# A change to a kernel

A Trainium2 kernel in Tile for eight cores. Each change is traced through the code before it is run; then its result is given, and at the end why.

## The inputs

From the reference program:

~~~python
D_MODEL = 1024
BATCH = 1
SEQ = 2048
DEPTH = 1
CHUNK = 64
N_PREV_CHUNKS = 8
BAND = N_PREV_CHUNKS + 1
D_MIX = D_MODEL
HEAD_DIM = 64
ATTN_WIDTH = D_MIX // 2
N_ATTN_HEADS = ATTN_WIDTH // HEAD_DIM
CONV_WIDTH = D_MIX // 4
CONV_K = 3
POOL_WIDTH = D_MIX - ATTN_WIDTH - CONV_WIDTH
POOL_WINDOWS = (2, 4, 8, 16)
N_POOL_GROUPS = len(POOL_WINDOWS)
POOL_GROUP = POOL_WIDTH // N_POOL_GROUPS
REL_CLIP = 128
D_IN = 3 * ATTN_WIDTH + 3 * CONV_WIDTH + POOL_WIDTH
D_FF = 4 * D_MODEL
EPS = 1e-6
NEG_INF = -1e30
kernel_name = "hybrid_chunked_attn_conv_pool_trunk"
_drawn_inputs = setup_float32
def setup_float32(seed: int = 0) -> dict:
    key = jax.random.key(0)
    ks = jax.random.split(key, 13)
    f32 = jnp.float32
    L = DEPTH
    x = jax.random.normal(ks[0], (BATCH, SEQ, D_MODEL), f32)
    norm1_g = 1.0 + 0.05 * jax.random.normal(ks[1], (L, D_MODEL), f32)
    w_in = jax.random.normal(ks[2], (L, D_MODEL, D_IN), f32) * D_MODEL ** -0.5
    q_norm_g = 1.0 + 0.05 * jax.random.normal(ks[3], (L, HEAD_DIM), f32)
    k_norm_g = 1.0 + 0.05 * jax.random.normal(ks[4], (L, HEAD_DIM), f32)
    rel_bias = 0.1 * jax.random.normal(ks[5], (L, N_ATTN_HEADS, 2 * REL_CLIP + 1), f32)
    conv_w = jax.random.normal(ks[6], (L, CONV_K, CONV_WIDTH), f32) * CONV_K ** -0.5
    pool_w = jax.random.normal(ks[7], (L, N_POOL_GROUPS, POOL_GROUP, POOL_GROUP), f32) * POOL_GROUP ** -0.5
    pool_scale = 0.5 + 0.1 * jax.random.normal(ks[8], (L, POOL_WIDTH), f32)
    w_out = jax.random.normal(ks[9], (L, D_MIX, D_MODEL), f32) * D_MIX ** -0.5
    norm2_g = 1.0 + 0.05 * jax.random.normal(ks[10], (L, D_MODEL), f32)
    w_mlp1 = jax.random.normal(ks[11], (L, D_MODEL, D_FF), f32) * D_MODEL ** -0.5
    w_mlp2 = jax.random.normal(ks[12], (L, D_FF, D_MODEL), f32) * D_FF ** -0.5
    return {"x": x, "norm1_g": norm1_g, "w_in": w_in, "q_norm_g": q_norm_g,
            "k_norm_g": k_norm_g, "rel_bias": rel_bias, "conv_w": conv_w,
            "pool_w": pool_w, "pool_scale": pool_scale, "w_out": w_out,
            "norm2_g": norm2_g, "w_mlp1": w_mlp1, "w_mlp2": w_mlp2}
def setup_float32(seed=0):
    import zlib
    import numpy as np
    out = dict(_drawn_inputs(seed))
    spreads = {}
    factors = {'q_norm_g': 8.0, 'k_norm_g': 8.0, 'rel_bias': 8.0}
    for name, (base, spread) in spreads.items():
        noise = np.random.default_rng([zlib.crc32(name.encode()), seed]).standard_normal(out[name].shape)
        drawn = base * np.exp(spread * noise) if base else spread * noise
        out[name] = __import__('jax').numpy.asarray(drawn.astype(out[name].dtype))
    for name, factor in factors.items():
        out[name] = (out[name] * factor).astype(out[name].dtype)
    return out
def setup_inputs():
    return {k: jnp.asarray(v).astype(jnp.bfloat16) for k, v in setup_float32(0).items()}
~~~

## The kernel

This version passes the check below.

~~~python
from contextlib import ExitStack
import numpy as np
import concourse.bass as bass
import concourse.tile as tile
from concourse import mybir
from concourse.libnrt import (
    PhysicalAddress,
    get_dma_mask_from_physical,
    logical_to_physical_core_id,
)
from concourse.masks import make_identity
BF = mybir.dt.bfloat16
F32 = mybir.dt.float32
ACT = mybir.ActivationFunctionType
ALU = mybir.AluOpType
POOL = mybir.EngineType.Pool
NCORE = 8
S = 2048
D = 1024
T = S // NCORE
NH = 8
DFF = 4096
EPS = 1e-6
NEG = -1e30
GROUPS = [list(range(8))]
def input_shard_spec():
    return {"x": (None, ("core_a", "core_b", "hbm"), None)}
def core_table():
    tab = np.zeros((NCORE, 128, 36), np.float32)
    tab[:, :, 0:32] = 1.0
    for t in range(2):
        for half in range(2):
            w = (2, 4, 8, 16)[2 * t + half]
            for pos in range(16):
                tab[0, 64 * half : 64 * half + 64, t * 16 + pos] = w / min(pos + 1, w)
    for r in range(NCORE):
        for hb in range(4):
            tab[r, :, 32 + hb] = 0.0 if 2 * r + hb >= 4 else NEG
    return tab
def routes(arm):
    rank = arm.logical % NCORE
    base = arm.logical - rank
    def to(q):
        dst = logical_to_physical_core_id(base + q, arm.node_id_4, trn_type="TRN2")
        return PhysicalAddress.from_phys(dst), get_dma_mask_from_physical(arm.pa.phys, dst)
    def lanes(q):
        src = logical_to_physical_core_id(base + q, arm.node_id_4, trn_type="TRN2")
        return get_dma_mask_from_physical(src, arm.pa.phys).bit_count()
    return rank, to, lanes
def kernel(tc, ins, outs):
    nc = tc.nc
    V, A, G, PE, SP = nc.vector, nc.scalar, nc.gpsimd, nc.tensor, nc.sync
    x_d = ins["x"][0]
    w_in, w_out = ins["w_in"][0], ins["w_out"][0]
    w1, w2 = ins["w_mlp1"][0], ins["w_mlp2"][0]
    out_d = outs[0][0]
    table = nc.inline_tensor(core_table(), name="core_table")
    with ExitStack() as es:
        const = es.enter_context(tc.tile_pool(name="const", bufs=1))
        wp = es.enter_context(tc.tile_pool(name="wp", bufs=11))
        act = es.enter_context(tc.tile_pool(name="act", bufs=1))
        tmp = es.enter_context(tc.tile_pool(name="tmp", bufs=2))
        psum = es.enter_context(
            tc.tile_pool(name="psum", bufs=1, space=bass.MemoryType.PSUM)
        )
        dram = es.enter_context(
            tc.tile_pool(name="dram", bufs=1, space=bass.MemoryType.DRAM)
        )
        es.enter_context(
            tc.manual_schedule(
                engines={
                    mybir.EngineType.PE, mybir.EngineType.Activation,
                    mybir.EngineType.DVE, POOL,
                }
            )
        )
        def mm_tile():
            return psum.tile([128, 512], F32, tag="mm", bufs=2, name="mm")
        def s_tile():
            return psum.tile([128, 1024], F32, tag="S", bufs=2, name="sps")
        def pt_tile():
            return psum.tile([128, 8, 128], BF, tag="PT", bufs=2, name="ptp")
        def pt32_tile():
            return psum.tile([128, 512], F32, tag="PT", bufs=2, name="pt32")
        xs = act.tile([128, 2, D], BF, name="xs")
        for t in range(2):
            SP.dma_start(out=xs[:, t, :], in_=x_d[t * 128 : (t + 1) * 128, :])
        loads = []
        def behind(dma, ins, why):
            tc.add_manual_dep(
                dma.ins, ins.ins.name,
                mybir.DependencyInfo(
                    mybir.DependencyClass.Sync, mybir.DependencyReason.DATA
                ),
                reason=why,
            )
        def load(dma):
            if len(loads) >= 3:
                behind(dma, loads[-3], "a short DMA queue for small transfers")
            loads.append(dma)
            return dma
        def win_chunk(w, c, name):
            t = wp.tile([128, 8, 256], BF, tag="w", name=name)
            return t, load(SP.dma_start(
                out=t[:],
                in_=w[:, c * 256 : (c + 1) * 256].rearrange("(k p) c -> p k c", p=128),
            ))
        def wide_chunk(w, c, kh, name):
            t = wp.tile([128, 4, 512], BF, tag="w", name=name)
            return t, load(SP.dma_start(
                out=t[:],
                in_=w[kh * 512 : (kh + 1) * 512, c * 512 : (c + 1) * 512].rearrange(
                    "(k p) c -> p k c", p=128
                ),
            ))
        cst = const.tile([32, 128], BF, name="cst")
        C_G1, C_G2, C_CW, C_PS = 0, 8, 16, 22
        V.memset(cst[:].bitcast(F32), 0.0)
        A.dma_start(
            out=cst[0:8, :], in_=ins["norm1_g"][0].rearrange("(k p) -> k p", p=128)
        )
        rb = const.tile([8, 257], BF, name="rb")
        A.dma_start(out=rb[:], in_=ins["rel_bias"][0])
        wide = {}
        for c in (1, 2, 0):
            for kh in range(2):
                wide[c, kh] = wide_chunk(w_in, c, kh, "win")[0]
        win = {}
        for c in (7, 9):
            win[c] = win_chunk(w_in, c, "win")[0]
        epst = const.tile([128, 2], F32, name="epst")
        V.memset(epst[:], EPS)
        warm = const.tile([128, 512], BF, name="warm")
        V.memset(warm[:].bitcast(F32), 0.0)
        A.activation(out=epst[:, 1:2], in_=epst[:, 0:1], func=ACT.Sqrt)
        ident = const.tile([128, 128], BF, name="ident")
        make_identity(nc, ident[:])
        for _ in range(6):
            ps = mm_tile()
            PE.matmul(ps[:], lhsT=warm[:, 0:128], rhs=warm[:], start=True, stop=True)
        rv = const.tile([8, 384], BF, name="rv")
        V.memset(rv[:, 383:384], 0.0)
        V.tensor_copy(out=rv[:, 0:127], in_=rb[:, 256:257].to_broadcast([8, 127]))
        V.tensor_copy(out=rv[:, 127:383], in_=rb[:, 256:0:-1])
        rvd = dram.tile([8, 384], BF, name="rvd")
        rap = rvd[:]
        rev = const.tile([128, 8, 256], BF, name="rev")
        G.dma_start(out=rvd[:], in_=rv[:])
        pid = nc.gpsimd.partition_id()
        tab = const.tile([128, 36], F32, name="tab")
        G.dma_start(
            out=tab[:],
            in_=table[bass.ds(pid, 1), :, :].rearrange("o p c -> (o p) c"),
        )
        kHalo = act.tile([128, 2, 4, 256], BF, name="kHalo")
        vh = act.tile([128, 2, 2, 512], BF, name="vh")
        uzh = act.tile([128, 36], F32, name="uzh")
        G.memset(kHalo[:].bitcast(F32), 0.0)
        G.memset(vh[:].bitcast(F32), 0.0)
        G.memset(uzh[:], 0.0)
        col1 = tc.collective(
            replica_groups=GROUPS, sems=3, alternate_barrier_sems=True,
            shared_outs=[kHalo[:], vh[:], uzh[:]],
        )
        c1 = col1.__enter__()
        cT = const.tile([128, 32], F32, name="cT")
        hT = act.tile([128, 8, T], BF, name="hT")
        ctp = mm_tile()
        PE.matmul(ctp[:, 0:8], lhsT=cst[0:8, :], rhs=ident[0:8, 0:8], start=True, stop=True)
        V.tensor_copy(out=cT[:, 0:8], in_=ctp[:, 0:8])
        ss = act.tile([128, 2], F32, name="ss")
        for t in range(2):
            junk = tmp.tile([128, D], BF, name="junk", bufs=1)
            A.activation(
                out=junk[:], in_=xs[:, t, :], func=ACT.Square, accum_out=ss[:, t : t + 1]
            )
            for kh in range(2):
                tp = pt_tile()
                for k in range(4):
                    kk = 4 * kh + k
                    PE.transpose(
                        tp[:, k, :], xs[:, t, kk * 128 : (kk + 1) * 128], ident[:]
                    )
                V.tensor_tensor(
                    out=hT[:, 4 * kh : 4 * kh + 4, t * 128 : (t + 1) * 128],
                    in0=tp[:, 0:4, :],
                    in1=cT[:, 4 * kh : 4 * kh + 4].unsqueeze(2).to_broadcast([128, 4, 128]),
                    op=ALU.mult,
                )
        rbc = const.tile([128, 8, 1], BF, name="rbc")
        A.dma_start(
            out=rbc[:],
            in_=ins["rel_bias"][0][:, 256:257].partition_broadcast(128),
        )
        gqk = const.tile([128, 2, 64], BF, name="gqk")
        for i, name in enumerate(("q_norm_g", "k_norm_g")):
            A.dma_start(out=gqk[:, i, :], in_=ins[name][0].partition_broadcast(128))
        A.dma_start(
            out=cst[8:16, :], in_=ins["norm2_g"][0].rearrange("(k p) -> k p", p=128)
        )
        A.dma_start(
            out=cst[16:22, :], in_=ins["conv_w"][0].rearrange("i (k p) -> (i k) p", p=128)
        )
        A.dma_start(
            out=cst[22:24, :], in_=ins["pool_scale"][0].rearrange("(k p) -> k p", p=128)
        )
        A.dma_start(
            out=rev[:],
            in_=bass.AP(rap.tensor, rap.offset, [[1, 128], [384, 8], [1, 256]]),
        )
        for _ in range(2):
            ps = mm_tile()
            PE.matmul(ps[:], lhsT=warm[:, 0:128], rhs=warm[:], start=True, stop=True)
        ms = act.tile([128, 2], F32, name="ms")
        V.tensor_scalar(
            out=ms[:], in0=ss[:], scalar1=1.0 / D, scalar2=EPS, op0=ALU.mult, op1=ALU.add
        )
        ems = act.tile([128, 2], F32, name="ems")
        V.tensor_scalar(out=ems[:], in0=ms[:], scalar1=EPS, scalar2=None, op0=ALU.mult)
        rp = act.tile([128, 2, 2], F32, name="rp")
        V.reciprocal(out=rp[:, 0, :], in_=ms[:])
        A.activation(out=rp[:, 1, :], in_=rp[:, 0, :], func=ACT.Sqrt)
        qz = act.tile([128, 2, 4, 256], BF, name="qz")
        V.memset(qz[0:64, 1].bitcast(F32), 0.0)
        V.memset(qz[64:128, 0].bitcast(F32), 0.0)
        ones = const.tile([128, 128], BF, name="ones")
        V.memset(ones[:], 1.0)
        bt = act.tile([128, 2, 8, 640], BF, tag="bt_ft", name="bt")
        def two(ap):
            return ap.rearrange("p (a t) -> p a t", a=2)
        iw = const.tile([128, 2], F32, name="iw")
        for t in range(2):
            for hf in range(2):
                V.memset(
                    iw[64 * hf : 64 * hf + 64, t : t + 1], 1.0 / (2, 4, 8, 16)[2 * t + hf]
                )
        G.tensor_tensor(
            out=two(tab[:, 0:32]), in0=two(tab[:, 0:32]),
            in1=iw[:].unsqueeze(2).to_broadcast([128, 2, 16]), op=ALU.mult,
        )
        flip = const.tile([128, 128], BF, name="flip")
        G.memset(flip[:], 0.0)
        G.affine_select(
            out=flip[:], in_=flip[:], compare_op=ALU.not_equal, fill=1.0, base=-127,
            pattern=[[1, 128]], channel_multiplier=1,
        )
        pw = const.tile([128, 2, 128], BF, name="pw")
        G.memset(pw[:].bitcast(F32), 0.0)
        for hf in range(2):
            lo = 64 * hf
            G.dma_start(
                out=pw[lo : lo + 64, :, lo : lo + 64],
                in_=ins["pool_w"][0].rearrange("(a b) c d -> b c a d", b=2)[hf],
            )
        mk = const.tile([128, 2, 384], BF, name="mk")
        for t in range(2):
            G.tensor_copy(
                out=mk[:, t, :].rearrange("p (b j) -> p b j", b=3),
                in_=tab[:, 32 + t : 35 + t].unsqueeze(2).to_broadcast([128, 3, 128]),
            )
            G.memset(mk[64:128, t, 0:64], NEG)
        G.memset(rev[64:128, :, 192:256], NEG)
        def rows_proj(dst, t, c, ks=range(8)):
            for k in ks:
                PE.matmul(
                    dst, lhsT=hT[:, k, t * 128 : (t + 1) * 128],
                    rhs=wide[c, k // 4][:, k % 4, :], start=(k == 0), stop=(k == 7),
                )
        def heads(ap):
            return ap.rearrange("p (h c) -> p h c", h=8)
        def head_sq(ps):
            sq = tmp.tile([128, 512], F32, tag="sq", name="sq")
            A.activation(out=sq[:], in_=ps, func=ACT.Square)
            return sq
        def head_norm(ps, t, gain, sq, between=lambda: None):
            src = ps
            if gain is not None:
                gp = tmp.tile([128, 512], F32, name="gp")
                V.tensor_tensor(
                    out=heads(gp[:]), in0=heads(ps),
                    in1=gain[:].to_broadcast([128, 8, 64]), op=ALU.mult,
                )
                src = gp[:]
            hs = tmp.tile([128, 8], F32, name="hs")
            V.tensor_reduce(
                out=hs[:], in_=heads(sq[:]), axis=mybir.AxisListType.X, op=ALU.add
            )
            V.tensor_scalar(
                out=hs[:], in0=hs[:], scalar1=1.0 / 64, scalar2=ems[:, t : t + 1],
                op0=ALU.mult, op1=ALU.add,
            )
            hi = tmp.tile([128, 8], F32, name="hi")
            V.reciprocal(out=hi[:], in_=hs[:])
            between()
            hr = tmp.tile([128, 8, 1], F32, name="hr")
            A.activation(out=hr[:, :, 0], in_=hi[:], func=ACT.Sqrt)
            nm = tmp.tile([128, 512], BF, name="nm")
            V.tensor_tensor(
                out=heads(nm[:]), in0=heads(src), in1=hr[:].to_broadcast([128, 8, 64]),
                op=ALU.mult,
            )
            return nm
        def flip4(nm):
            tp = pt_tile()
            for e in range(4):
                PE.transpose(tp[:, e, :], nm[:, e * 128 : (e + 1) * 128], ident[:])
            return tp
        kT = act.tile([128, 4, 256], BF, name="kT")
        vN = act.tile([128, 2, 512], BF, name="vN")
        kn = []
        kps = [s_tile() for _ in range(2)]
        for ks in (range(4), range(4, 8)):
            for t in range(2):
                rows_proj(kps[t][:, 0:512], t, 1, ks)
        for t in range(2):
            ps = kps[t]
            kn.append(head_norm(ps[:, 0:512], t, None, head_sq(ps[:, 0:512])))
        vps = [mm_tile() for _ in range(2)]
        def k_T(t):
            tp = flip4(kn[t])
            A.copy(out=kT[:, :, t * 128 : (t + 1) * 128], in_=tp[:, 0:4, :])
        def v_out(t):
            V.tensor_scalar(
                out=vN[:, t, :], in0=vps[t][:], scalar1=rp[:, 1, t : t + 1], scalar2=None,
                op0=ALU.mult,
            )
        rows_proj(vps[0][:], 0, 2)
        v_out(0)
        rows_proj(vps[1][:], 1, 2, range(4))
        k_T(0)
        rows_proj(vps[1][:], 1, 2, range(4, 8))
        qps = [s_tile()]
        rows_proj(qps[0][:, 0:512], 0, 0, range(2))
        k_T(1)
        v_out(1)
        def halo_send(dst, src, sem):
            for arm in tc.SwitchCoreId([POOL], n=256):
                rank, to, lanes = routes(arm)
                for step in (1, 2):
                    if rank + step < NCORE:
                        pa, mask = to(rank + step)
                        c1.remote_dma(
                            dst[:, 2 - step], src[:], remote_sem=sem,
                            pid=pa.pnc, routing_id=pa.rid, dma_engine_mask=mask,
                        )
                if rank == NCORE - 1 and dst is kHalo:
                    c1.wait_entry_barrier(synchronizes=[kHalo[:]])
        def halo_wait(dst, sem):
            for arm in tc.SwitchCoreId([POOL], n=256):
                rank, to, lanes = routes(arm)
                n = sum(lanes(rank - s) for s in (1, 2) if rank >= s)
                if n:
                    c1.wait_inc(sem, n, acquire=[dst[:]])
        rps = act.tile([128, 2, 4], BF, name="rps")
        rpf = rp[:].rearrange("p a t -> p (a t)")
        V.tensor_copy(out=rps[:, 0, :], in_=rpf)
        V.tensor_tensor(out=rps[:, 1, :], in0=rpf, in1=rps[:, 0, :], op=ALU.subtract)
        halo_send(kHalo, kT, c1.sems[0])
        dg = act.tile([128, 2, 4, 128], BF, name="dg")
        for part in range(2):
            G.tensor_tensor(
                out=dg[:, part], in0=ident[:].unsqueeze(1).to_broadcast([128, 4, 128]),
                in1=rps[:, part, :].unsqueeze(2).to_broadcast([128, 4, 128]), op=ALU.mult,
            )
        gq = const.tile([128, 1, 64], F32, name="gq")
        V.scalar_tensor_tensor(
            out=gq[:, 0, :], in0=gqk[:, 0, :], scalar=0.125, in1=gqk[:, 1, :],
            op0=ALU.mult, op1=ALU.mult,
        )
        rbf = const.tile([128, 8], F32, name="rbf")
        V.tensor_copy(out=rbf[:], in_=rbc[:, :, 0])
        def bt0_far(h):
            return V.tensor_scalar(
                out=bt[:, 0, h, 0:384], in0=mk[:, 0, :], scalar1=rbf[:, h : h + 1],
                scalar2=None, op0=ALU.add,
            )
        def bt1_far(h0, h1):
            G.tensor_tensor(
                out=bt[:, 1, h0:h1, 0:384],
                in0=mk[:, 1:2, :].to_broadcast([128, h1 - h0, 384]),
                in1=rbc[:, h0:h1].to_broadcast([128, h1 - h0, 384]), op=ALU.add,
            )
        bt1_far(0, 4)
        halo_wait(kHalo, c1.sems[0])
        halo_send(vh, vN, c1.sems[2])
        bt1_far(4, 8)
        for h in range(6):
            far = bt0_far(h)
        for c in (8, 6):
            win[c], d_ = win_chunk(w_in, c, "win")
            behind(d_, far, "weights behind the K exchange")
        def bias_near(i):
            ps = pt32_tile()
            PE.matmul(
                ps[:], lhsT=flip[:],
                rhs=rev[:, 2 * i : 2 * i + 2, :].rearrange("p h j -> p (h j)"),
                start=True, stop=True,
            )
            A.copy(
                out=bt[:, 1, 2 * i : 2 * i + 2, 384:640],
                in_=ps[:].rearrange("p (h j) -> p h j", h=2),
            )
        Rb = act.tile([128, 2, 256], F32, name="Rb")
        def norm_cols():
            ctp = mm_tile()
            PE.matmul(
                ctp[:, 0:24], lhsT=cst[0:32, :], rhs=ident[0:32, 8:32], start=True, stop=True
            )
            A.copy(out=cT[:, 8:32], in_=ctp[:, 0:24])
        def norm_rows():
            msp = mm_tile()
            for part in range(2):
                PE.matmul(
                    msp[:], lhsT=ones[:], rhs=dg[:, part].rearrange("p a t -> p (a t)"),
                    start=(part == 0), stop=(part == 1),
                )
            A.copy(out=Rb[:].rearrange("p a t -> p (a t)"), in_=msp[:])
        qn = []
        for t in range(2):
            if t:
                qps.append(s_tile())
            rows_proj(qps[t][:, 0:512], t, 0, range(0 if t else 2, 8))
            qsq = head_sq(qps[t][:, 0:512])
            for i in (2 * t, 2 * t + 1):
                bias_near(i)
            if t == 0:
                norm_cols()
                qn.append(head_norm(qps[0][:, 0:512], 0, gq, qsq, lambda: bt0_far(6)))
        norm_rows()
        def q_T(t):
            tp = flip4(qn[t])
            for hf in range(2):
                lo, hi = 64 * hf, 64 * hf + 64
                A.copy(
                    out=qz[lo:hi, hf, :, t * 128 : (t + 1) * 128], in_=tp[lo:hi, 0:4, :]
                )
        halo_wait(vh, c1.sems[2])
        mixT = act.tile([128, 8, T], BF, name="mixT")
        r2b = Rb[:, 0:1, :].to_broadcast([128, 2, 256])
        r1b = Rb[:, 1:2, :].to_broadcast([128, 2, 256])
        gcs = act.tile([128, 512], F32, name="gcs")
        gbs = act.tile([128, 512], F32, name="gbs")
        zt = act.tile([128, 2, 2 + T], F32, name="zt")
        ut = act.tile([128, 2, 16 + T], F32, name="ut")
        uzo = act.tile([128, 36], F32, name="uzo")
        conv_y = act.tile([128, 2, T], F32, name="conv_y")
        gts = {}
        def gate_mm(c, ns):
            if 0 in ns:
                gts[c] = gts[{6: 9, 8: 7}[c]] if c in (6, 8) else mm_tile()
            gps = gts[c]
            for n in ns:
                j, k = n // 8, n % 8
                PE.matmul(
                    gps[:, j * 256 : (j + 1) * 256],
                    lhsT=win[c][:, k, j * 128 : (j + 1) * 128], rhs=hT[:, k, :],
                    start=(k == 0), stop=(k == 7),
                )
        def gate7_out():
            V.tensor_tensor(out=two(gcs[:]), in0=two(gts[7][:]), in1=r2b, op=ALU.mult)
        def gate8_out():
            V.tensor_tensor(
                out=zt[:, :, 2:], in0=two(gts[8][:]), in1=two(gcs[:]), op=ALU.mult
            )
        def gate9_out():
            V.tensor_tensor(out=ut[:, :, 16:], in0=two(gts[9][:]), in1=r1b, op=ALU.mult)
            V.tensor_copy(out=two(uzo[:, 0:32]), in_=ut[:, :, T : T + 16])
        def uz_tail():
            V.tensor_copy(out=two(uzo[:, 32:36]), in_=zt[:, :, T : T + 2])
        def gate6_out():
            V.tensor_tensor(out=two(gbs[:]), in0=two(gts[6][:]), in1=r1b, op=ALU.mult)
        def conv(j, lo, hi):
            cw = lambda i: cT[:, C_CW + 2 * i + j : C_CW + 2 * i + j + 1]
            ya = tmp.tile([128, T], F32, name="cva")
            V.tensor_scalar(
                out=ya[:, lo:hi], in0=zt[:, j, lo:hi], scalar1=cw(0), scalar2=None,
                op0=ALU.mult,
            )
            for i, yb in ((1, tmp.tile([128, T], F32, name="cvb")), (2, conv_y[:, j])):
                V.scalar_tensor_tensor(
                    out=yb[:, lo:hi], in0=zt[:, j, lo + i : hi + i], scalar=cw(i),
                    in1=ya[:, lo:hi], op0=ALU.mult, op1=ALU.add,
                )
                ya = yb
        def uz_send():
            for arm in tc.SwitchCoreId([POOL], n=256):
                rank, to, lanes = routes(arm)
                if rank + 1 < NCORE:
                    pa, mask = to(rank + 1)
                    c1.remote_dma(
                        uzh[:], uzo[:], remote_sem=c1.sems[1],
                        pid=pa.pnc, routing_id=pa.rid, dma_engine_mask=mask,
                    )
        def uz_wait():
            for arm in tc.SwitchCoreId([POOL], n=256):
                rank, to, lanes = routes(arm)
                if rank >= 1:
                    c1.wait_inc(c1.sems[1], lanes(rank - 1), acquire=[uzh[:]])
            col1.__exit__(None, None, None)
        gate_mm(7, range(8))
        near = []
        def first_unit():
            V.tensor_copy(out=bt[:, 0, :, 512:640], in_=bt[:, 1, :, 512:640])
            near.append(
                V.tensor_scalar(
                    out=bt[:, 0, :, 384:512], in0=bt[:, 1, :, 384:512],
                    scalar1=tab[:, 35:36], scalar2=None, op0=ALU.add,
                )
            )
            bt0_far(7)
            q_T(0)
            gate_mm(7, range(8, 16))
            scores(0)
            gate_mm(9, range(2))
            scores(1)
            row_max(0)
            row_max(1)
        def halo_in():
            G.tensor_copy(out=zt[:, :, 0:2], in_=two(uzh[:, 32:36]))
            G.tensor_copy(out=ut[:, :, 0:16], in_=two(uzh[:, 0:32]))
        pl_m = act.tile([128, 2, T], BF, name="pl_m")
        pl_ps = {}
        def pool_part(j):
            lo, hi = 32, 16 + T
            n = hi - lo
            w0 = (2, 8)[j]
            cur, off, s = ut[:, j, lo - 16 : hi], 0, 1
            while s < w0:
                nxt = tmp.tile([128, 16 + n], F32, name=f"pl{s}", bufs=1)
                G.tensor_tensor(
                    out=nxt[:, off + s :], in0=cur[:, off + s :],
                    in1=cur[:, off : 16 + n - s], op=ALU.add,
                )
                off += s
                s *= 2
                cur = nxt[:, :]
            big = tmp.tile([128, n], F32, name="plb", bufs=1)
            G.tensor_copy(out=big[0:64, :], in_=cur[0:64, 16:])
            G.tensor_tensor(
                out=big[64:128, :], in0=cur[64:128, 16:],
                in1=cur[64:128, 16 - s : 16 + n - s], op=ALU.add,
            )
            G.tensor_tensor(
                out=big[:], in0=big[:], in1=iw[:, j : j + 1].to_broadcast([128, n]),
                op=ALU.mult,
            )
            G.tensor_tensor(
                out=pl_m[:, j, 16:], in0=big[:], in1=ut[:, j, lo:hi], op=ALU.subtract
            )
        def pool_head():
            s1 = tmp.tile([128, 2, 32], F32, name="hs1", bufs=1)
            G.tensor_tensor(
                out=s1[:, :, 1:], in0=ut[:, :, 1:32], in1=ut[:, :, 0:31], op=ALU.add
            )
            s2 = tmp.tile([128, 32], F32, name="hs2", bufs=1)
            G.tensor_tensor(
                out=s2[:, 3:], in0=s1[:, 1, 3:], in1=s1[:, 1, 1:30], op=ALU.add
            )
            s4 = tmp.tile([128, 32], F32, name="hs4", bufs=1)
            G.tensor_tensor(out=s4[:, 7:], in0=s2[:, 7:], in1=s2[:, 3:28], op=ALU.add)
            big = tmp.tile([128, 2, 16], F32, name="hsb", bufs=1)
            for j, (cur, w) in enumerate(((s1[:, 0, :], 2), (s4[:], 8))):
                G.tensor_copy(out=big[0:64, j, :], in_=cur[0:64, 16:])
                G.tensor_tensor(
                    out=big[64:128, j, :], in0=cur[64:128, 16:],
                    in1=cur[64:128, 16 - w : 32 - w], op=ALU.add,
                )
            G.tensor_tensor(out=big[:], in0=big[:], in1=two(tab[:, 0:32]), op=ALU.mult)
            G.tensor_tensor(
                out=pl_m[:, :, 0:16], in0=big[:], in1=ut[:, :, 16:32], op=ALU.subtract
            )
        def pool_mm(j):
            if j == 0:
                pl_ps[0] = pt32_tile()
            PE.matmul(
                pl_ps[0][:, j * T : (j + 1) * T], lhsT=pw[:, j, :], rhs=pl_m[:, j, :],
                start=True, stop=True,
            )
        def pool_out():
            V.tensor_tensor(
                out=mixT[:, 6:8, :], in0=two(pl_ps[0][:]),
                in1=cT[:, C_PS : C_PS + 2].unsqueeze(2).to_broadcast([128, 2, T]),
                op=ALU.mult,
            )
        def conv_pool_engine(j):
            terms = []
            for i in range(3):
                p = tmp.tile([128, T - 2], F32, name=f"ch{i}", bufs=1)
                col = C_CW + 2 * i + j
                G.tensor_tensor(
                    out=p[:], in0=zt[:, j, 2 + i : T + i],
                    in1=cT[:, col : col + 1].to_broadcast([128, T - 2]), op=ALU.mult,
                )
                terms.append(p)
            G.tensor_tensor(out=terms[1][:], in0=terms[1][:], in1=terms[0][:], op=ALU.add)
            G.tensor_tensor(
                out=conv_y[:, j, 2:], in0=terms[2][:], in1=terms[1][:], op=ALU.add
            )
        def conv_head():
            terms = []
            for i in range(3):
                p = tmp.tile([128, 2, 2], F32, name=f"hc{i}", bufs=1)
                col = C_CW + 2 * i
                G.tensor_tensor(
                    out=p[:], in0=zt[:, :, i : i + 2],
                    in1=cT[:, col : col + 2].unsqueeze(2).to_broadcast([128, 2, 2]),
                    op=ALU.mult,
                )
                terms.append(p)
            G.tensor_tensor(out=terms[1][:], in0=terms[1][:], in1=terms[0][:], op=ALU.add)
            G.tensor_tensor(
                out=conv_y[:, :, 0:2], in0=terms[2][:], in1=terms[1][:], op=ALU.add
            )
        def conv_gate(j):
            G.tensor_tensor(
                out=mixT[:, 4 + j, :], in0=conv_y[:, j, :], in1=gbs[:, j * T : (j + 1) * T],
                op=ALU.mult,
            )
        x1 = act.tile([128, 2, D], F32, name="x1")
        h2T = act.tile([128, 8, T], BF, name="h2T")
        ss2 = act.tile([128, 2], F32, name="ss2")
        ops = {}
        def out_mm(t, c2, steps, tile=mm_tile):
            if (t, c2) not in ops:
                ops[t, c2] = tile()
            for i in steps:
                e = (0, 1, 2, 3, 6, 7, 4, 5)[i] if t == 0 else (4 + i) % 8
                PE.matmul(
                    ops[t, c2][:, 0:512], lhsT=mixT[:, e, t * 128 : (t + 1) * 128],
                    rhs=wide[3 + c2, e // 4][:, e % 4, :], start=(i == 0), stop=(i == 7),
                )
        def out_res(t, c2):
            half = slice(c2 * 512, (c2 + 1) * 512)
            xb = tmp.tile([128, 512], BF, name="x1b", bufs=3)
            V.tensor_tensor(
                out=xb[:], in0=ops[t, c2][:, 0:512], in1=xs[:, t, half], op=ALU.add
            )
            A.copy(out=x1[:, t, half], in_=ops[t, c2][:, 0:512])
            return xb
        def residual(t, c2):
            half = slice(c2 * 512, (c2 + 1) * 512)
            G.tensor_tensor(
                out=x1[:, t, half], in0=x1[:, t, half], in1=xs[:, t, half], op=ALU.add
            )
        def to_h2T(t, c2, xb):
            tp = pt_tile()
            for k in range(4):
                PE.transpose(tp[:, k, :], xb[:, k * 128 : (k + 1) * 128], ident[:])
            g0 = C_G2 + 4 * c2
            V.tensor_tensor(
                out=h2T[:, 4 * c2 : 4 * c2 + 4, t * 128 : (t + 1) * 128], in0=tp[:, 0:4, :],
                in1=cT[:, g0 : g0 + 4].unsqueeze(2).to_broadcast([128, 4, 128]),
                op=ALU.mult,
            )
        def sumsq2(t):
            junk = tmp.tile([128, D], BF, name="junk", bufs=1)
            A.activation(
                out=junk[:], in_=x1[:, t, :], func=ACT.Square, accum_out=ss2[:, t : t + 1]
            )
        def k_slice(hp, b):
            if b < 4:
                return kHalo[:, b // 2, hp, (b % 2) * 128 : (b % 2 + 1) * 128]
            return kT[:, hp, (b - 4) * 128 : (b - 3) * 128]
        def v_slice(h, b):
            if b < 4:
                return vh[:, b // 2, b % 2, h * 64 : h * 64 + 64]
            return vN[:, b - 4, h * 64 : h * 64 + 64]
        units = [(t, h) for t in range(2) for h in range(NH)]
        NU = len(units)
        ssum = [tmp.tile([128, 8], F32, name=f"ssum{t}", bufs=1) for t in range(2)]
        sps, prs, tps, pTs, oacc, yas = {}, {}, {}, {}, {}, {}
        def scores(i):
            t, h = units[i]
            hp, hf = h // 2, h % 2
            sps[i] = s_tile()
            for b in (4, 3, 2, 1, 0):
                PE.matmul(
                    sps[i][:, b * 128 : (b + 1) * 128],
                    lhsT=qz[:, hf, hp, t * 128 : (t + 1) * 128],
                    rhs=k_slice(hp, t + b), start=True, stop=True,
                )
        sbs = {}
        def row_max(i):
            t, h = units[i]
            sb = tmp.tile([128, 640], F32, name="sb", bufs=2)
            nmx = tmp.tile([128, 1], F32, name="nmx", bufs=4)
            V.tensor_tensor_reduce(
                out=sb[:], in0=sps[i][:, 0:640], in1=bt[:, t, h, :], scale=-1.0,
                scalar=3.0e38, op0=ALU.add, op1=ALU.min, accum_out=nmx[:],
            )
            sbs[i] = sb, nmx
        def exps(i):
            t, h = units[i]
            sb, nmx = sbs[i]
            prs[i] = tmp.tile([128, 640], BF, name="pr", bufs=3)
            A.activation(
                out=prs[i][:], in_=sb[:], func=ACT.Exp, scale=-1.0, bias=nmx[:],
                accum_out=ssum[t][:, h : h + 1],
            )
        def transposes(i):
            tps[i] = pt_tile()
            for b in range(5):
                PE.transpose(
                    tps[i][:, b, :], prs[i][:, b * 128 : (b + 1) * 128], ident[:]
                )
        def copies(i):
            pTs[i] = tmp.tile([128, 5, 128], BF, name="pT", bufs=5)
            if i in (0, 2, 4, 6, 7, 8, 10, 12, 13, 15):
                V.tensor_copy(out=pTs[i][:], in_=tps[i][:, 0:5, :])
            else:
                A.copy(out=pTs[i][:], in_=tps[i][:, 0:5, :])
        def pv(i):
            t, h = units[i]
            if h == 0:
                oacc[t] = gts[7]
            for b in range(5):
                PE.matmul(
                    oacc[t][:, h * 64 : h * 64 + 64], lhsT=pTs[i][:, b, :],
                    rhs=v_slice(h, t + b), start=(b == 0), stop=(b == 4),
                )
        def y_scale(t, h0, h1):
            n = h1 - h0
            rs = tmp.tile([128, n, 1], F32, name=f"rs{n}")
            V.reciprocal(out=rs[:, :, 0], in_=ssum[t][:, h0:h1])
            ya = yas[t, h0] = tmp.tile([128, n * 64], BF, name=f"ya{n}")
            V.tensor_tensor(
                out=ya[:].rearrange("p (h c) -> p h c", h=n),
                in0=oacc[t][:, h0 * 64 : h1 * 64].rearrange("p (h c) -> p h c", h=n),
                in1=rs[:].to_broadcast([128, n, 64]), op=ALU.mult,
            )
        def y_T(t, h0, h1):
            n = (h1 - h0) // 2
            tp = pt_tile()
            for e in range(n):
                PE.transpose(
                    tp[:, e, :], yas[t, h0][:, e * 128 : (e + 1) * 128], ident[:]
                )
            A.copy(
                out=mixT[:, h0 // 2 : h0 // 2 + n, t * 128 : (t + 1) * 128],
                in_=tp[:, 0:n, :],
            )
        xb = {}
        fill = {0: (9, range(2, 9)), 1: (9, range(9, 16))}
        cuts = (0, 6, 11, 16)
        fill.update({2 + i: (8, range(cuts[i], cuts[i + 1])) for i in range(3)})
        cuts6 = (0, 2, 2, 4, 5, 6, 7, 8, 10, 12, 14, 16)
        fill.update({5 + i: (6, range(cuts6[i], cuts6[i + 1])) for i in range(11)})
        qn.append(head_norm(qps[1][:, 0:512], 1, gq, qsq, first_unit))
        kv_done = near[0]
        A.activation(out=epst[:, 1:2], in_=epst[:, 0:1], func=ACT.Exp)
        def after_kv(dma):
            behind(dma, kv_done, "weights behind the K and V exchange")
        for c in range(2):
            for kh in range(2):
                wide[3 + c, kh], d_ = wide_chunk(w_out, c, kh, "wo")
                after_kv(d_)
        w1c = []
        for c in range(16):
            t_, d_ = win_chunk(w1, c, "w1c")
            after_kv(d_)
            w1c.append(t_)
        w2c = {}
        for dh in range(2):
            for c in range(8):
                w2c[dh, c] = wide_chunk(w2, dh, c, "w2c")[0]
        for i in range(NU + 4):
            if 1 < i < NU:
                row_max(i)
            if 3 <= i < NU + 3:
                copies(i - 3)
            if i == 15:
                y_scale(0, 0, 8)
            if i == 0:
                gate7_out()
            if i == 3:
                gate9_out()
                pool_part(0)
                pool_part(1)
            if i == 5:
                gate8_out()
                uz_tail()
                uz_send()
                conv_pool_engine(1)
                uz_wait()
                halo_in()
                conv_head()
                pool_head()
            if i == 16:
                gate6_out()
                conv_gate(1)
                pool_out()
                conv(0, 2, T)
                conv_gate(0)
            if i == 17:
                y_scale(1, 0, 4)
            if i < NU:
                exps(i)
            if 2 <= i < NU + 2:
                transposes(i - 2)
            if i in fill:
                gate_mm(*fill[i])
            if i == 4:
                q_T(1)
            if i == 15:
                pool_mm(0)
                pool_mm(1)
                pv(8)
            if i == 16:
                y_T(0, 0, 8)
                pv(9)
                pv(10)
                pv(11)
            if i == 17:
                out_mm(0, 0, range(4), s_tile)
                pv(12)
                pv(13)
            if i == 18:
                y_T(1, 0, 4)
                out_mm(0, 1, range(4), s_tile)
                pv(14)
            if i == 19:
                out_mm(0, 0, range(4, 8))
                xb[0, 0] = out_res(0, 0)
                pv(15)
                y_scale(1, 4, 8)
                out_mm(0, 1, range(4, 8))
                y_T(1, 4, 8)
            if 5 <= i < 13:
                pv(i - 5)
            if i + 2 < NU:
                scores(i + 2)
        to_h2T(0, 0, xb[0, 0])
        xb[0, 1] = out_res(0, 1)
        out_mm(1, 0, range(6))
        out_mm(1, 1, range(6), s_tile)
        to_h2T(0, 1, xb[0, 1])
        out_mm(1, 0, (6, 7))
        xb[1, 0] = out_res(1, 0)
        out_mm(1, 1, (6, 7))
        xb[1, 1] = out_res(1, 1)
        for t in range(2):
            for c2 in range(2):
                residual(t, c2)
        fT = act.tile([128, 32, T], BF, tag="bt_ft", name="fT")
        def m1(dst, c, t0, n):
            for j in range(2):
                for k in range(8):
                    PE.matmul(
                        dst[:, j * 256 + t0 : j * 256 + t0 + n],
                        lhsT=w1c[c][:, k, j * 128 : (j + 1) * 128],
                        rhs=h2T[:, k, t0 : t0 + n],
                        start=(k == 0), stop=(k == 7),
                    )
        def m1_out(src, c):
            rl = tmp.tile([128, 512], F32, tag="sq", name="rl")
            A.activation(out=rl[:], in_=src, func=ACT.Relu)
            return V.tensor_tensor(
                out=fT[:, 2 * c : 2 * c + 2, :].rearrange("p a t -> p (a t)"),
                in0=rl[:], in1=rl[:], op=ALU.mult,
            )
        first = [s_tile(), mm_tile(), s_tile()]
        m1(first[0], 0, 0, 128)
        to_h2T(1, 0, xb[1, 0])
        m1(first[1], 1, 0, 128)
        to_h2T(1, 1, xb[1, 1])
        m1(first[2], 2, 0, 128)
        for c in range(3):
            m1(first[c], c, 128, 128)
            m1_out(first[c][:, 0:512], c)
        for t in range(2):
            sumsq2(t)
        inv2 = act.tile([128, 2], F32, name="inv2")
        V.tensor_scalar(
            out=inv2[:], in0=ss2[:], scalar1=1.0 / D, scalar2=EPS, op0=ALU.mult, op1=ALU.add
        )
        V.reciprocal(out=inv2[:], in_=inv2[:])
        for c in range(3, 16):
            ps = mm_tile()
            m1(ps, c, 0, 256)
            m1_out(ps[:], c)
        NP = 6
        gath = [
            act.tile([128, 7, (512, 512, 512, 256, 128, 128)[i]], BF, name=f"gath{i}")
            for i in range(NP)
        ]
        for g in gath:
            G.memset(g[:].bitcast(F32), 0.0)
        col2 = tc.collective(
            replica_groups=GROUPS, sems=NP, alternate_barrier_sems=True, shared_outs=[g[:] for g in gath]
        )
        c2 = col2.__enter__()
        pieces = [(0, 0, 0, 512), (1, 0, 0, 512), (0, 1, 0, 512), (1, 1, 0, 256),
                  (1, 1, 256, 128), (1, 1, 384, 128)]
        for i, (t, dh, c0, n) in enumerate(pieces):
            ps = mm_tile()
            for f in range(32):
                PE.matmul(
                    ps[:, 0:n], lhsT=fT[:, f, t * 128 : (t + 1) * 128],
                    rhs=w2c[dh, f // 4][:, f % 4, c0 : c0 + n],
                    start=(f == 0), stop=(f == 31),
                )
            col = dh * 512 + c0
            yo = act.tile([128, n], BF, name=f"yo{i}")
            V.scalar_tensor_tensor(
                out=yo[:], in0=ps[:, 0:n], scalar=inv2[:, t : t + 1],
                in1=x1[:, t, col : col + n], op0=ALU.mult, op1=ALU.add,
            )
            for arm in tc.SwitchCoreId([POOL], n=256):
                rank, to, lanes = routes(arm)
                if rank:
                    pa, mask = to(0)
                    c2.remote_dma(
                        gath[i][:, rank - 1, :], yo[:], remote_sem=c2.sems[i],
                        pid=pa.pnc, routing_id=pa.rid, dma_engine_mask=mask,
                    )
                else:
                    if i == 0:
                        c2.wait_entry_barrier(synchronizes=[gath[0][:]])
                    c2.wait_inc(
                        c2.sems[i], sum(lanes(r) for r in range(1, NCORE)),
                        acquire=[gath[i][:]],
                    )
            SP.dma_start(out=out_d[t * 128 : (t + 1) * 128, col : col + n], in_=yo[:])
            SP.dma_start(
                out=out_d.rearrange("(r a p) c -> a p r c", a=2, p=128)[
                    t, :, 1:8, col : col + n
                ],
                in_=gath[i][:],
            )
        col2.__exit__(None, None, None)
~~~

## The check

Each version is built for the chip and then run in the instruction-level simulator with its race detector on. The run must end, and the outputs must be finite and agree with the reference within bounds. A version can fail by a data race, a semaphore race, a deadlock, NaN or inf, wrong values, a read of memory that it has not written, or a refusal by the build. The simulator fills memory that was never written with NaN and refuses most reads of bytes that still belong to an earlier tile. Tile gives a tile its slot at its first write; tiles of one tag take their slots in the order in which the code first writes them, while other ready work may be reordered; a deadlock over slots is found when the kernel is built.

## Change 1, to the kernel above

~~~diff
--- before.py
+++ after.py
@@ -743,7 +743,7 @@
         fill = {0: (9, range(2, 9)), 1: (9, range(9, 16))}
         cuts = (0, 6, 11, 16)
         fill.update({2 + i: (8, range(cuts[i], cuts[i + 1])) for i in range(3)})
-        cuts6 = (0, 2, 2, 4, 5, 6, 7, 8, 10, 12, 14, 16)
+        cuts6 = (0, 3, 3, 5, 7, 8, 10, 11, 12, 13, 14, 16)
         fill.update({5 + i: (6, range(cuts6[i], cuts6[i + 1])) for i in range(11)})
         qn.append(head_norm(qps[1][:, 0:512], 1, gq, qsq, first_unit))
         kv_done = near[0]
@@ -768,7 +768,7 @@
                 row_max(i)
             if 3 <= i < NU + 3:
                 copies(i - 3)
-            if i == 15:
+            if i == 14:
                 y_scale(0, 0, 8)
             if i == 0:
                 gate7_out()
@@ -804,23 +804,23 @@
             if i == 15:
                 pool_mm(0)
                 pool_mm(1)
+                y_T(0, 0, 8)
                 pv(8)
-            if i == 16:
-                y_T(0, 0, 8)
                 pv(9)
                 pv(10)
+            if i == 16:
+                out_mm(0, 0, range(4), s_tile)
                 pv(11)
             if i == 17:
-                out_mm(0, 0, range(4), s_tile)
+                out_mm(0, 1, range(4), s_tile)
                 pv(12)
                 pv(13)
             if i == 18:
                 y_T(1, 0, 4)
-                out_mm(0, 1, range(4), s_tile)
+                out_mm(0, 0, range(4, 8))
+                xb[0, 0] = out_res(0, 0)
                 pv(14)
             if i == 19:
-                out_mm(0, 0, range(4, 8))
-                xb[0, 0] = out_res(0, 0)
                 pv(15)
                 y_scale(1, 4, 8)
                 out_mm(0, 1, range(4, 8))
~~~

### Trace

**Step 1, the hunks.**
- `cuts6` changes how the sixteen chunk-6 gate matmuls are spread over trips 5 to 15. They go into `gts[9]`, an `mm` bank.
- `y_scale(0, 0, 8)` moves from trip 15 to 14. It reads `gts[7]` (as `oacc[0]`) and `ssum[0]`.
- `y_T(0, 0, 8)` moves from trip 16 to 15, between `pool_mm(1)` and `pv(8)`. It takes a `PT` tile.
- `pv(9)` and `pv(10)` move to trip 15. They read `pT` tiles.
- The first halves of `out_mm(0, 0)` and `out_mm(0, 1)` move to trips 16 and 17 (tag `S`). The second half of `out_mm(0, 0)`, with `out_res(0, 0)`, moves to trip 18.

**Step 2, the gate cuts.** Trip 5 runs n = 0..2, trip 6 runs `range(3, 3)`, trip 7 runs 3 and 4, trip 10 runs 8 and 9, and trip 15 runs 14 and 15. All sixteen appear once, in order. `if 0 in ns` holds only at trip 5, so `gts[6] = gts[9]` is set before use. n = 8 has `start=(k == 0)` after the first half has closed at n = 7, so the shared bank's `first_mm` clearing, which the Trainium skill describes on its PSUM page, harms no open group. `gate6_out` at trip 16 follows n = 15.

**Step 3, the earlier y_scale.** `if 5 <= i < 13: pv(i - 5)` places `pv(7)` at trip 12. `exps(7)` is at trip 7. At trip 14 all eight heads and sums exist. `pv(8)` overwrites `oacc` columns at trip 15, after the read; Tile tracks that write-after-read. This move holds.

**Step 4, PT slots around trip 15.** `pt_tile` and `pt32_tile` share tag `PT`, `bufs=2`. Call the slots P and Q. Trip 13 writes `tps[11]` in Q, and trip 14 writes `tps[12]` in P. At trip 15:
- `copies(12)` reads P, while `copies(11)` read Q at trip 14.
- `transposes(13)` takes Q.
- `pool_mm(0)` takes P for `pl_ps[0]`.
- `y_T(0, 0, 8)` asks for a third tile while P and Q are both occupied.

Q is released by `copies(13)` and P by `pool_out()`, both written at trip 16. Can either run while PE waits at `y_T`?

**Step 5, what copies(13) needs.** Its source is ready: `transposes(13)` precedes `y_T` on PE and rests on `exps(13)` from trip 13. Its destination is `pTs[13]`, from `tmp.tile([128, 5, 128], BF, name="pT", bufs=5)`. Counting tiles: `copies(12)` at trip 15 has filled `pTs[12]`; `pv(0)` to `pv(7)` have released tiles 0 to 7; tiles 8, 9, 10, 11 and 12 are live. That is five of five. `copies(13)` must therefore wait for `pv(8)`, the sole reader of `pTs[8]`.

In the new order `pv(8)` is written after `y_T(0, 0, 8)`. PE is listed in `tc.manual_schedule(engines=...)`, so its code order is its queue order as the kernel is written. The Trainium skill's TensorE page states that matmuls start and complete in program order, and only weight loads are pulled ahead. `pv(8)` cannot pass a transpose that is waiting for its slot.

**Step 6, the other exit.** Could `pool_out()` free P first? It is a `V.tensor_tensor`, written at trip 16 after `copies(13)`. Index 13 is in the tuple `(0, 2, 4, 6, 7, 8, 10, 12, 13, 15)`, so that copy is also on `V`. DVE is in the manual list and is an in-order queue; `pool_out` sits behind the blocked copy. The cycle is closed: `y_T(0)` waits for `copies(13)` or `pool_out`, both of which wait for `pv(8)`, which waits behind `y_T(0)`.

Before the edit `pv(8)` stood at trip 15 with no `y_T` ahead of it, so `pTs[8]` was freed and `copies(13)` could run.

**Step 7, remaining places.** `out_mm(0, 0, range(4), s_tile)` at trip 16 needs an `S` slot; `row_max(14)` and `row_max(15)`, at trips 14 and 15, free both. It reads `mixT` 0..3, written by `y_T`'s copy ahead of it. `out_mm(0, 0, range(4, 8))` at trip 18 reads `mixT` 6, 7, 4, 5, written by `pool_out` and `conv_gate` at trip 16. `xb[0, 0]` is set before `to_h2T(0, 0, ...)`. None of these adds a fault.

**Step 8, weighing.** The slot cycle over `PT` and `pT` is fixed by counts and code order and does not depend on timing. The other moves are ordered by tracked dependencies. The forecast is a deadlock over slots, likely found at build. The remaining doubt is whether the manual schedule could still move `pv(8)` ahead of `y_T`.

Verdict before the run: it deadlocks (chance of passing: 5 in 100).

### Result

The version deadlocked.

~~~text
concourse.bass_interp.DeadlockException: Deadlock detected!
Tile pT_2765 (needed by I-2766, InstTensorCopy from kernel.py::709) is waiting for a slot of tag 'pT' (without tag= or offset=, a tile's tag is its name) of pool 'tmp' (bufs=5); all of that tag's slots are held by pT_2641, pT_2666, pT_2691, pT_2711, pT_2729.
Tile ptp_2744 (needed by I-2745, InstMatmult from kernel.py::735) is waiting for a slot of tag 'PT' of pool 'psum' (bufs=2); all of that tag's slots are held by pt32_2741, ptp_2733.
Tile w1c_1822 (needed by I-1823, InstDMACopy from kernel.py::104) is waiting for a slot of tag 'w' of pool 'wp' (bufs=11); all of that tag's slots are held by w1c_1808, w1c_1810, w1c_1812, w1c_1814, w1c_1816, w1c_1818, w1c_1820, wo_1800, wo_1802, wo_1804, wo_1806.
If the tiles on a line above must be live at the same time, raise bufs= for their tag or give some of them another tag.
Core 0, ins I-1825, InstDMACopy from kernel.py::104 deadlocked waiting for instruction I-1823, InstDMACopy from kernel.py::104 to start in instruction I-1825
Core 0, ins I-1827, InstDMACopy from kernel.py::104 deadlocked waiting for instruction I-1825, InstDMACopy from kernel.py::104 to start in instruction I-1827
Core 0, ins I-1835, InstDMACopy from kernel.py::104 deadlocked waiting for instruction I-1833, InstDMACopy from /opt
~~~

## Trying a fix

Steps 4 to 6 found it: pT_2765 is `copies(13)`'s tile, pT_2641 is `pTs[8]`, ptp_2744 is `y_T(0, 0, 8)`'s tile, and pt32_2741 and ptp_2733 are `pl_ps[0]` and `tps[13]`. The `w` line follows from the stall. The repair must put `pv(8)` ahead of `y_T(0, 0, 8)`.

~~~diff
--- before.py
+++ after.py
@@ -805,6 +805,6 @@
                 pool_mm(0)
                 pool_mm(1)
+                pv(8)
                 y_T(0, 0, 8)
-                pv(8)
                 pv(9)
                 pv(10)
~~~

`pv(8)` needs only `pTs[8]` and the finished `y_scale(0, 0, 8)`. It frees one `pT` slot, so `copies(13)` releases `tps[13]` and `y_T` gets its `PT` slot. `pv(9)` and `pv(10)` then free slots for `copies(14)` and `copies(15)`. Trips 16 to 19 never need a third live `PT` or `S` tile. Buffer sizes stay unchanged. A small risk remains that the stall hid a later fault in the moved output projections. Chance of passing: 93 in 100.

The patched version passed the check.

The run confirms that writing `pv(8)` ahead of `y_T(0, 0, 8)` removes the deadlock; it was not run on a chip. The patch cures the fault and keeps the change's other moves. `y_T` gives up its place ahead of one `pv`. Beyond `pTs[8]` and the finished `y_scale(0, 0, 8)`, which the try names as its only needs, `pv(8)` also reads `vh` and `vN`, both written long before, and queues behind both `pool_mm` calls. The order of `pv(8)` and `y_T(0, 0, 8)` is not the only place to mend, as "must" in the try suggests: by the counts, writing `pool_mm(0)` behind `pv(8)` would also leave P to `y_T(0, 0, 8)`.

## Why change 1 failed

The deciding rule comes from the code and Tile's slot rule: PE and DVE are in `tc.manual_schedule`, so their written order holds, and the first write of a tile whose tag has no free slot holds back everything behind it on the same engine. A release that rests on an instruction behind that write cannot come. Before the change, `pv(8)` stood ahead of `y_T(0, 0, 8)`, which protected the same lines.

On a chip. The build stops while the instructions are being ordered, so no program exists and nothing reaches a chip.

The trace in hindsight. The forecast was right, and by the right cause. Steps 4 to 6 decided it, and their counts of held slots agree with the message. The doubt in step 8, "whether the manual schedule could still move `pv(8)` ahead of `y_T`", is settled: it did not. The moves of step 7 also stand in the patched version, so its reading of them is consistent with that pass. None of these steps rested on left-out lines.

To carry over. When an instruction that takes a slot is moved earlier on an engine kept in written order, list what holds each slot of its tag and follow each release. At least one release must come without anything queued behind the moved instruction, whether the release needs it directly, through a slot of another tag, or through the written order of another engine.
